# A change to a kernel

A Trainium2 kernel in Tile. Each change is traced through the code before it is run; then its result is given, and at the end why.

## The inputs

From the reference program:

~~~python
D_MODEL = 1024
BATCH = 1
SEQ = 2048
DEPTH = 1
CHUNK = 64
D_MIX = D_MODEL
D_SSM = D_MIX // 2
D_ATT = D_MIX - D_SSM
SSM_GROUP = 16
N_SSM_GROUPS = D_SSM // SSM_GROUP
SSM_STATE = 64
HEAD_DIM = 64
N_HEADS = D_ATT // HEAD_DIM
LEFT_CHUNKS = 8
BAND = (LEFT_CHUNKS + 1) * CHUNK
MAX_REL = 128
D_FF = -(-8 * D_MODEL // (3 * 256)) * 256
D_IN = D_SSM + 3 * D_ATT
EPS = 1e-6
DT_MIN = 1e-3
DT_MAX = 1e-1
kernel_name = "hymba_s5_chunked_attention_block"
_drawn_inputs = setup_inputs
def setup_inputs(seed: int = 0) -> dict:
    key = jax.random.key(seed)
    ks = jax.random.split(key, 24)
    f32 = jnp.float32
    L, G, P, H = DEPTH, N_SSM_GROUPS, SSM_STATE, SSM_GROUP
    def nrm(k, shape, scale):
        return jax.random.normal(k, shape, f32) * scale
    def gain(k, n):
        return 1.0 + 0.05 * jax.random.normal(k, (L, n), f32)
    lam_re = -0.5 + 0.01 * jax.random.normal(ks[3], (L, G, P), f32)
    lam_im = math.pi * jnp.arange(P, dtype=f32)[None, None, :] + 0.01 * jax.random.normal(ks[4], (L, G, P), f32)
    log_dt = jax.random.uniform(ks[5], (L, G), f32, math.log(DT_MIN), math.log(DT_MAX))
    return {
        "x": jax.random.normal(ks[0], (BATCH, SEQ, D_MODEL), f32),
        "norm_mix_g": gain(ks[1], D_MODEL),
        "w_in": nrm(ks[2], (L, D_MODEL, D_IN), D_MODEL ** -0.5),
        "ssm_lam_re": lam_re,
        "ssm_lam_im": lam_im,
        "ssm_log_dt": log_dt,
        "ssm_b_re": nrm(ks[6], (L, G, P, H), (2.0 * H) ** -0.5),
        "ssm_b_im": nrm(ks[7], (L, G, P, H), (2.0 * H) ** -0.5),
        "ssm_c_re": nrm(ks[8], (L, G, H, P), (2.0 * P) ** -0.5),
        "ssm_c_im": nrm(ks[9], (L, G, H, P), (2.0 * P) ** -0.5),
        "ssm_d": nrm(ks[10], (L, G, H), 1.0),
        "ssm_w_glu": nrm(ks[11], (L, D_SSM, D_SSM), D_SSM ** -0.5),
        "ssm_b_glu": nrm(ks[12], (L, D_SSM), 0.02),
        "attn_rel_bias": nrm(ks[13], (L, N_HEADS, 2 * MAX_REL + 1), 0.5),
        "norm_ssm_out_g": gain(ks[14], D_SSM),
        "norm_att_out_g": gain(ks[15], D_ATT),
        "w_out": nrm(ks[16], (L, D_MIX, D_MODEL), D_MIX ** -0.5),
        "norm_ffn_g": gain(ks[17], D_MODEL),
        "w_gate": nrm(ks[18], (L, D_MODEL, D_FF), D_MODEL ** -0.5),
        "w_up": nrm(ks[19], (L, D_MODEL, D_FF), D_MODEL ** -0.5),
        "w_down": nrm(ks[20], (L, D_FF, D_MODEL), D_FF ** -0.5),
        "norm_final_g": 1.0 + 0.05 * jax.random.normal(ks[21], (D_MODEL,), f32),
    }
def setup_inputs(seed=0):
    import zlib
    import numpy as np
    out = dict(_drawn_inputs(seed))
    spreads = {}
    factors = {'ssm_lam_re': 200.0,
     'ssm_b_glu': 8.0,
     'ssm_lam_im': 35.184,
     'ssm_log_dt': 40.232,
     'ssm_b_re': 49.168,
     'ssm_b_im': 49.328,
     'ssm_c_re': 49.432,
     'ssm_c_im': 49.312}
    for name, (base, spread) in spreads.items():
        noise = np.random.default_rng([zlib.crc32(name.encode()), seed]).standard_normal(out[name].shape)
        drawn = base * np.exp(spread * noise) if base else spread * noise
        out[name] = __import__('jax').numpy.asarray(drawn.astype(out[name].dtype))
    for name, factor in factors.items():
        out[name] = (out[name] * factor).astype(out[name].dtype)
    return out
~~~

## The kernel

This version passes the check below. Parts that the changes do not touch are left out, as marked.

~~~python
import math
from contextlib import ExitStack
from itertools import chain, cycle, islice
import concourse.bass as bass
import concourse.tile as tile
from concourse import mybir
from concourse.masks import make_identity
F32 = mybir.dt.float32
F32R = mybir.dt.float32r
I32 = mybir.dt.int32
AF = mybir.ActivationFunctionType
ALU = mybir.AluOpType
AX = mybir.AxisListType
P = 128
SEQ, D = 2048, 1024
KT = D // P
DS = 512
NG, CH, NS = 32, 16, 64
NPR = NG // 2
L = 8
NC = SEQ // L
GB, GP = 4, 2
H, HD = 8, 64
SB = 512
NSB = SEQ // SB
# ... lines 26 to 30 left out
NSMALL = 100
# ... lines 32 to 48 left out
CUT = -8, -2, 2, 7, 13, 19, 24
CUTL = -8, -2, 2, 7, 13, 19, 23
ORDER = "sptf"
PINA = True
YL = 8
YX = 9
X1B = 6
TAIL = (0, 512), (512, 256), (768, 256)
MAGIC = 12582912.0
F2 = NF // 2
SB_, CB_, GB_ = 5, 5, 10
# ... lines 60 to 66 stand in the diff
class Ordered:
    def __init__(self, tc):
        self.tc = tc
    def matmul(self, *a, **b):
        return self.tc.keep_in_program_order(self.tc.nc.tensor.matmul(*a, **b))
    def transpose(self, *a, **b):
        return self.tc.keep_in_program_order(self.tc.nc.tensor.transpose(*a, **b))
class K:
    def __init__(self, tc, io):
        self.tc, self.nc, self.io = tc, tc.nc, io
        self.n = 0
        self.te = Ordered(tc)
        self.ta = self.te if PINA else tc.nc.tensor
    def t(self, pool, tag, shape, dt=F32, **kw):
        self.n += 1
        return pool.tile(list(shape), dt, tag=tag, name=f"{tag}_{self.n}", **kw)
def f32(ap):
    return ap.bitcast(F32)
def newton(k, pool, ps, n, w):
    V = k.nc.vector
    v, f, y, o = (k.t(pool, t, [P, w], bufs=2) for t in ("nv", "nf", "ny", "no"))
    V.tensor_scalar(v[:], ps, 1.0 / n, EPS, op0=ALU.mult, op1=ALU.add)
    V.tensor_copy(f[:], v[:].bitcast(I32))
    V.tensor_scalar(f[:], f[:], -0.5, 1597463007.0, op0=ALU.mult, op1=ALU.add)
    V.tensor_copy(y[:].bitcast(I32), f[:])
    V.tensor_scalar(v[:], v[:], -0.5, None, op0=ALU.mult)
    for a, b in ((y, o), (o, y), (y, o)):
        V.tensor_tensor(f[:], a[:], a[:], op=ALU.mult)
        V.tensor_tensor(f[:], f[:], v[:], op=ALU.mult)
        V.scalar_tensor_tensor(b[:], f[:], 1.5, a[:], op0=ALU.add, op1=ALU.mult)
    return o
def tok_sums(k, te, ps, c, sq):
    for i in range(4):
        te.matmul(ps[:, c + i : c + i + 1], sq[:, i * P : (i + 1) * P], k.ones[:], start=True, stop=True)
def spread(k, te, pb, o, c):
    for i in range(4):
        te.matmul(pb[:, i * P : (i + 1) * P], o[:, c + i : c + i + 1].to_broadcast([P, P]), k.ident[:], start=True, stop=True)
def rstd_steps(k, te, psum, pool, tag, sq, n, out, **kw):
    nt = out.shape[-1] // P
    ps = k.t(psum, *tag, **kw)
    sqs = sq if isinstance(sq, list) else [sq]
    for i in range(nt):
        for m, sq in enumerate(sqs):
            te.matmul(ps[:, i : i + 1], sq[:, i * P : (i + 1) * P], k.ones[:], start=m == 0, stop=m == len(sqs) - 1)
    with k.tc.high_priority():
        o = newton(k, pool, ps[:, :nt], n, nt)
    yield
    pb = k.t(psum, *tag, **kw)
    for i in range(nt):
        te.matmul(pb[:, i * P : (i + 1) * P], o[:, i : i + 1].to_broadcast([P, P]), k.ident[:], start=True, stop=True)
    k.nc.scalar.copy(out, pb[:, : nt * P])
    yield
def mm3(te, out, whi, wlo, xhi, xlo, first, last, **kw):
    te.matmul(out, whi, xhi, start=first, stop=False, **kw)
    te.matmul(out, whi, xlo, start=False, stop=False, **kw)
    te.matmul(out, wlo, xhi, start=False, stop=last, **kw)
def split(k, hi, lo, raw, lo_eng=None):
    nc = k.nc
    return nc.scalar.copy(hi, raw), (lo_eng or nc.gpsimd).tensor_tensor(lo, raw, f32(hi), op=ALU.subtract)
def ssm_prologue(k, ident, S):
    tc, nc, io = k.tc, k.nc, k.io
    V = nc.vector
    with tc.tile_pool(name="pro", bufs=1) as p:
        lr, li, ld = (k.t(p, n, [P, NPR]) for n in ("lr", "li", "ld"))
        nc.gpsimd.dma_start(lr[:], io["lam_re"])
        nc.gpsimd.dma_start(li[:], io["lam_im"])
# ... lines 133 to 139 left out
        ddt = k.t(p, "ddt", [CH, NG])
# ... lines 141 to 143 left out
        small = k.t(p, "small", [P, NSMALL, NPR])
# ... lines 145 to 223 left out
        def cmul(our, oui, xr, xi, yr, yi, shape, neg=False, eng=V, tag="cm"):
# ... lines 225 to 227 left out
            def v(m):
                a = k.t(p, tag + m, [P, w])[:, :n]
                if len(shape) == 3:
                    return a.rearrange("p (a b c) -> p a b c", a=shape[0], b=shape[1])
                return a.rearrange("p (a b) -> p a b", a=shape[0])
            for out, op, y1, y2 in ((our, ops[0], yr, yi), (oui, ops[1], yi, yr)):
                t1, t2 = v("1"), v("2")
                ins = eng.tensor_tensor(t1, xr, y1, op=ALU.mult)
                if n > 256:
                    k.tc.keep_in_program_order(ins)
# ... lines 238 to 244 stand in the diff
                    k.te.transpose(ps[:, c, :], wt[c][:, q].rearrange("p j c -> p (j c)"), ident[:])
                nc.scalar.copy(bst[:, 2 * q : 2 * q + 2].rearrange("p g c n -> p c g n"), ps[:, :2].rearrange("p c (g n) -> p c g n", g=2))
                if q % 2:
                    yield
            nc.gpsimd.dma_start(S["bst"][b_], bst.rearrange("p g c n -> p (g c n)"))
        bbr, bbi = k.t(p, "bbr", [P, NPR, CH]), k.t(p, "bbi", [P, NPR, CH])
        def bc(a, n):
            return a.unsqueeze(2).to_broadcast([P, NPR, n])
        cmul(bbr[:], bbi[:], bc(fr[:], CH), bc(fi[:], CH), br[:], bi[:], [NPR, CH])
        pr, pi = k.t(p, "pr", [P, NPR, 9]), k.t(p, "pi", [P, NPR, 9])
        V.memset(pr[:, :, 0:1], 1.0)
        V.memset(pi[:, :, 0:1], 0.0)
        V.tensor_copy(pr[:, :, 1:2], ar[:].unsqueeze(2))
        V.tensor_copy(pi[:, :, 1:2], ai[:].unsqueeze(2))
        def extend(tr, ti, base, n, **kw):
            def b(a):
                return a[:, :, base : base + 1].to_broadcast([P, NPR, n])
            o = 1 if tr.shape[2] == 9 else 0
            cmul(tr[:, :, base + 1 : base + 1 + n], ti[:, :, base + 1 : base + 1 + n],
                 tr[:, :, o : o + n], ti[:, :, o : o + n], b(tr), b(ti), [NPR, n], **kw)
        extend(pr, pi, 1, 1)
        extend(pr, pi, 2, 2)
        extend(pr, pi, 4, 4)
        def pc(a, qs, n):
            return a[:, qs, :n].unsqueeze(3).to_broadcast([P, 4, n, CH])
        def rc(a, qs):
# ... lines 271 to 282 stand in the diff
            cmul(vt[0], vt[1], pc(pr, qs, 9), pc(pi, qs, 9), cc(cr, qs, 9), cc(ci, qs, 9), [4, 9, CH], neg=True)
            for g2 in range(2):
# ... lines 285 to 296 stand in the diff
        k.tc.keep_in_program_order(G.tensor_copy(a8[:, 0, :, 0:1], pr[:, :, 8:9]))
        G.tensor_copy(a8[:, 1, :, 0:1], pi[:, :, 8:9])
        for b_ in (0, 1, 3):
            extend(a8[:, 0], a8[:, 1], b_, b_ + 1, **kw)
        G.tensor_copy(a8[:, :, :, 8:9], a8[:, :, :, 7:8])
        for b_ in (0, 1, 3):
            extend(a8[:, 0, :, 8:], a8[:, 1, :, 8:], b_, b_ + 1, **kw)
# ... lines 304 to 336 stand in the diff
    tc, nc, io = k.tc, k.nc, k.io
    with ExitStack() as cx:
# ... lines 339 to 344 stand in the diff
        wh, wl = k.t(p1, "wuh", [P, KT, DS], F32R), k.t(p1, "wul", [P, KT, DS], F32R)
        te = k.te
        X, ST, pbs = {}, {}, {}
        def halves(t):
            return [t[:, :SB], t[:, SB:]]
        def operands(b):
            if b % 2 == 0:
                ts = [k.t(aw, f"{n}{q}", [P, SB], F32R)[:] for q in range(KT) for n in ("hi", "lo")]
            else:
                ts = []
                for _ in range(2):
                    ts += halves(k.t(aw, "raw", [P, 1024], F32R, bufs=2)[:])
                w = k.t(aw, "w", [P, 2, 1024], F32R, bufs=WB)
                ts += halves(w[:, 0]) + halves(w[:, 1])
                ts += [k.t(aw, "xt", [P, SB], F32R, bufs=XB)[:] for _ in range(2)]
                ts += [k.t(aw, f"{n}{q}x", [P, SB], F32R)[:] for q in range(DB) for n in ("hi", "lo")]
            return list(zip(ts[::2], ts[1::2]))
        def prep(b, each=None):
            X[b] = operands(b)
            for q in range(KT):
                if each:
                    if q % 2 == 0:
                        xn = next(xns)
                    raw = xn[:, q % 2 * DS : q % 2 * DS + DS]
                    nc.sync.dma_start(raw, io["w_u"][q * P : (q + 1) * P, :])
                    nc.scalar.copy(wh[:, q, :], raw)
                    nc.vector.tensor_tensor(wl[:, q, :], raw, f32(wh[:, q, :]), op=ALU.subtract)
                xt = k.t(p3, "xt", [P, SB])
                nc.sync.dma_start(xt[:], io["xp"][q * P : (q + 1) * P, b * SB : (b + 1) * SB])
# ... lines 374 to 392 stand in the diff
            return a.rearrange("p (j c) -> p j c", j=L)
        def spread_(b):
            ps = k.t(psum2, "pp", [P, SB])
            spread(k, te, ps, ST[b], 0)
            rsn = S["rsn"][:, b * SB : (b + 1) * SB]
            if b == 0:
                nc.scalar.copy(rsn, ps[:])
                pbs[b] = cj(rsn)
            else:
                pb = k.t(p1, "pb", [P, SB])
                nc.scalar.copy(pb[:], ps[:])
                nc.scalar.copy(cj(rsn), jc(pb[:]))
                pbs[b] = jc(pb[:])
        def evac(b, f, ps):
            us = k.t(p3, "us", [P, L, NC // NSB])
            nc.vector.tensor_tensor(us[:], (jc if b else cj)(ps[:]), pbs[b], op=ALU.mult)
            nc.gpsimd.dma_start(S["u"][f * P : (f + 1) * P, b], us[:])
        def group(b, f, pf=False):
            ps = k.t(k.pfs, "pf", [P, SB]) if pf else k.t(psum, "ps", [P, SB])
            for q in range(KT):
                mm(b, f, ps, q)
            return ps
        def finish(b, pss):
            with tc.high_priority():
                spread_(b)
                for f in range(4):
                    evac(b, f, pss[f])
        def long(n):
            for _ in range(n):
                next(pro)
        pro = ssm_prologue(k, ident, S)
        next(pro)
        held = [k.t(psum, "ps", [P, SB]) for _ in range(4)]
        def first(q):
            for f in range(4):
                mm(BLOCKS[0], f, held[f], q)
        xs = [k.t(aw, "w", [P, 2, 1024], bufs=WB) for _ in range(2)]
        xns = cycle([x[:, m] for x in xs for m in range(2)])
        prep(BLOCKS[0], first)
        with tc.high_priority(offset=-LATER):
            next(pro)
        sums(BLOCKS[0])
        for n in range(1, NSB):
# ... lines 436 to 462 stand in the diff
    U = k.t(p, "U", [P, GB, NC])
    def load(out, in_):
        ins = nc.sync.dma_start(out, in_)
        if b == 0:
            k.tc.keep_in_program_order(ins)
    for j in range(L):
        load(U[j * CH : (j + 1) * CH].rearrange("c g (n t) -> c g n t", n=NSB), S["u"].rearrange("(c g) n j t -> c g n j t", c=CH)[:, GB * b : GB * b + GB, :, j])
    gs = slice(GB * b, GB * b + GB)
    bst = k.t(p, "Bst", [P, GB, P])
    load(bst[:].rearrange("p g m -> p (g m)"), S["bst"][b // 2][:, (b % 2) * GB * P : (b % 2 + 1) * GB * P])
    tm = k.t(p, "Tm", [P, GB, P])
    for i in range(L):
        load(tm[i * CH : (i + 1) * CH], S["kt"].rearrange("c g a m -> c g (a m)")[:, gs, P - CH * i : 2 * P - CH * i])
    vm = k.t(p, "Vm", [P, GB, P])
    load(vm[:], S["v"].rearrange("q g c n m -> (c n) (q g) m")[:, gs, CH:])
    for _ in range(YL):
        yield
    X = k.t(p, "X", [P, 2, GP, NC])
    for q in range(GP):
        ps = k.t(psum, "pj", [P, 2, NC], bufs=2)
        for g2 in range(2):
            k.ta.matmul(ps[:, g2, :], bst[:, 2 * q + g2, :], U[:, 2 * q + g2, :], start=True, stop=True)
        for g2 in range(2):
            for c in range(2):
                nc.scalar.copy(X[g2 * NS : (g2 + 1) * NS, c, q, :], ps[c * NS : (c + 1) * NS, g2, :])
        yield
    a8 = S["a8"]
    qs = slice(GP * b, GP * b + GP)
    Xk = X[:].rearrange("p r q (k s) -> p r q k s", s=8)
    Xe = Xk[:, :, :, :, 7].rearrange("p r q (a b) -> p r q a b", b=8)
    def step(dst, src, e, n):
        ar = a8[:, 0, qs, (0, 7, 15)[e]].unsqueeze(1).to_broadcast([P, 2, GP]).unsqueeze(3).to_broadcast([P, 2, GP, n])
        aw = S["sw"][:, e, :, qs].unsqueeze(3).to_broadcast([P, 2, GP, n])
        t = k.t(p, "st1", [P, 2, GP, NC // 8])
        t2 = k.t(p, "st2", [P, 2, GP, NC // 8])
        eng.tensor_tensor(t[:, :, :, :n], src, ar, op=ALU.mult)
        eng.tensor_tensor(t2[:, :, :, :n], src[:, ::-1], aw, op=ALU.mult)
        eng.tensor_tensor(dst, dst, t[:, :, :, :n], op=ALU.add)
        eng.tensor_tensor(dst, dst, t2[:, :, :, :n], op=ALU.add)
    def carry(dst, end, i0, n):
        for c in range(2):
            for e in range(2):
                t = k.t(p, "fx", [P, GP, NC // 8, 7])[:, :, :n]
                pw = a8[:, c if e == 0 else 1 - c, qs, i0 : i0 + 7].unsqueeze(2).to_broadcast([P, GP, n, 7])
                eng.tensor_tensor(t, end[:, e].unsqueeze(3).to_broadcast([P, GP, n, 7]), pw, op=ALU.mult)
# ... lines 508 to 512 left out
    for b_ in range(1, 8):
        step(Xe[:, :, :, :, b_], Xe[:, :, :, :, b_ - 1], 1, 4)
# ... lines 515 to 525 left out
    for g2 in range(2):
        for c in range(2):
            eng.dma_start(XGv[c * NS : (c + 1) * NS, :, g2, 1:], X[g2 * NS : (g2 + 1) * NS, c, :, : NC - 1])
    for _ in range(YX):
# ... lines 530 to 532 left out
        ps = k.t(psum, "pj", [P, 2, NC], bufs=2)
        for g2 in range(2):
# ... lines 535 to 559 left out
def att_phase(k, ident, S, aw, x0, roots):
    tc, nc, io, pfs = k.tc, k.nc, k.io, k.pfs
    with ExitStack() as cx:
        hT, vts, qk, keep = {0: tuple(zip(*x0))}, {}, {}, {}
# ... lines 564 to 578 left out
        def hT_unit(sb, q0=0, q1=KT):
# ... lines 580 to 588 left out
            for q in range(q0, q1):
                yield
                load(q + 2)
                xt = xts[q]
# ... lines 593 to 598 left out
        def qk_unit(sb, pr):
# ... lines 600 to 611 left out
            pss = []
            for c in range(2):
                if c == 0 or not both:
                    cc = range(2) if both else (c,)
                    pss += [k.t(pfs, "pf", [P, 512]) for _ in cc]
                    for q in range(KT):
                        cs = slice(q * P, (q + 1) * P)
                        for m in cc:
                            wh, wl = ws[m]
                            mm3(k.ta, pss[m][:], wh[:, cs], wl[:, cs], hi[q], lo[q], q == 0, q == KT - 1)
# ... lines 622 to 625 left out
                ps = pss[c]
                if sb == 0:
                    t = k.t(aa, "yt", [P, SB]) if pr else k.t(aw, "xt", [P, SB], bufs=XB)
                    nc.vector.tensor_tensor(t[:], ps[:], S["rsn"][:, :SB], op=ALU.mult)
                    ps = t
                for hh in range(2):
                    q2h, q2l, k2 = ts[hh]
                    a = slice(hh * 64, hh * 64 + 64)
                    o = slice(64 - hh * 64, 128 - hh * 64)
# ... lines 635 to 639 left out
                    else:
                        nc.scalar.copy(k2[a, -SB:], ps[a, :])
                        nc.vector.tensor_tensor(k2[o, -SB:], ps[a, :], f32(k2[a, -SB:]), op=ALU.subtract)
                        if sb < NSB - 1:
# ... lines 644 to 646 left out
        def v_unit(sb, fh):
            ws = [load_w(sb, 8 + 2 * r + fh) for r in range(2)]
            yield
            for i in range(4):
                vts[4 * sb + i, fh] = k.t(pv, f"v{fh}", [P, H // 2, 2 * HD], F32R)
            hi, lo = hT[sb]
            for i in range(4):
                ps = k.t(pfs, "pf", [P, 256])
                ic = slice(i * P, (i + 1) * P)
                for q in range(KT):
                    cs = slice((q % 4) * 256, (q % 4 + 1) * 256)
# ... lines 658 to 665 left out
                        keep_w(8 + 2 * r + fh)
                vt = vts[4 * sb + i, fh]
                pv3 = ps[:].rearrange("p (h d) -> p h d", h=4)
                if sb == 0:
                    r = roots()[:, i : i + 1]
                    nc.scalar.activation(vt[:, :, :HD], pv3, AF.Copy, scale=r)
                    nc.vector.scalar_tensor_tensor(vt[:, :, HD:], pv3, r, f32(vt[:, :, :HD]), op0=ALU.mult, op1=ALU.subtract)
                else:
                    nc.scalar.copy(vt[:, :, :HD], pv3)
                    nc.vector.tensor_tensor(vt[:, :, HD:], pv3, f32(vt[:, :, :HD]), op=ALU.subtract)
                yield
# ... lines 677 to 687 stand in the diff
            if qp == 0:
                hd = st_head[sb, h] = Head()
                hd.nb = nbs.pop(h) if nbs else load_nb(h)
                hd.s = {}
                hd.p = None
            hd = st_head[sb, h]
            if qp == 2 and (sb, h) < (NSB - 1, H - 1):
                nbs[(h + 1) % H] = load_nb((h + 1) % H)
            q2h, q2l, k2 = qk[sb, pr][hh]
            k0 = max(qp, 4) if sb == 0 else qp
# ... lines 698 to 700 left out
            ps = k.t(psum2, "sc", [P, 2, 512])
            for c in range(nch):
                c0 = k0 * P + c * half + k2.shape[1] - 2 * SB
                cols = slice(c0, c0 + half)
                for n, q2 in ((0, q2h), (1, q2l)):
                    k.ta.matmul(ps[:, c, :half], q2[:, qp * P : (qp + 1) * P], k2[:, cols], start=n == 0, stop=n == 1)
            s = k.t(aa, "s", [P, 640], bufs=3)
            mn = k.t(aa, "mn", [P, 1], bufs=4)
            if (hh, qp) == (0, 0):
                sums[sb, pr] = k.t(aa, "sm", [P, 2, 4], bufs=3)
            nc.vector.tensor_tensor_reduce(
                s[:, :nk].rearrange("p (a b) -> p a b", a=nch), ps[:, :nch, :half],
                hd.nb[:, nk - 1 :: -1].rearrange("p (a b) -> p a b", a=nch), 1.0, 3e38, ALU.add, ALU.min, mn[:])
            nc.scalar.activation(s[:, :nk], s[:, :nk], AF.Exp, bias=mn[:], scale=-1.0, accum_out=sums[sb, pr][:, hh, qp : qp + 1])
            hd.s[qp] = s, k0
        def transp(st):
            sb, pr, hh, qp = st
            hd = st_head[sb, 2 * pr + hh]
            if qp == 0:
                hd.p = k.t(aa, "pth", [P, 5, 4, P], F32R), k.t(aa, "ptl", [P, 5, 4, P], F32R)
# ... lines 721 to 723 left out
            for kb in range(k0, qp + 5):
                k.ta.transpose(pt[:, kb % 5, :], s[:, (kb - k0) * P : (kb - k0 + 1) * P], ident[:])
            runs = [(0, 5)] if sb else ([(4, 5)] if qp == 0 else [(4, 5), (0, qp)])
            for a, b in runs:
                nc.scalar.copy(pth[:, a:b, qp, :], pt[:, a:b, :])
                nc.vector.tensor_tensor(ptl[:, a:b, qp, :], pt[:, a:b, :], f32(pth[:, a:b, qp, :]), op=ALU.subtract)
        def pv_head(st):
            sb, pr, hh, _ = st
            h = 2 * pr + hh
            pth, ptl = st_head[sb, h].p
            if hh == 0:
                yas[sb, pr] = k.t(aa, "ya", [P, SB])
            if hh == 1:
                rs = k.t(aa, "rs", [P, 2, 4], bufs=2)
                nc.vector.reciprocal(rs[:], sums[sb, pr][:])
                rb = rbs[sb, pr] = k.t(aa, "rb", [P, 4, 2, HD])
                nc.scalar.copy(rb[:], rs[:].rearrange("p h i -> p i h").unsqueeze(3).to_broadcast([P, 4, 2, HD]))
# ... lines 741 to 743 left out
            for n, kb in enumerate(kbs):
                a, b = max(0, kb - 4), min(3, kb) + 1
                vt = vts[4 * (sb - 1) + kb, h // 4][:, h % 4, :]
                for m, px in ((0, pth), (1, ptl)):
                    k.ta.matmul(yp[:, a * P : b * P], vt, px[:, kb % 5, a:b, :].rearrange("p a b -> p (a b)"),
                                     start=n == 0 and m == 0, stop=n == len(kbs) - 1 and m == 1)
            yt = k.t(aa, "yt", [P, SB])
            nc.scalar.copy(yt[:64], yp[64:128, :])
            nc.vector.tensor_tensor(ya[hh * 64 : hh * 64 + 64, :], yp[0:64, :], yt[:64], op=ALU.add)
        def pv_scale(st):
            sb, pr, _, _ = st
            ya, rb = yas[sb, pr], rbs.pop((sb, pr))
            pb = k.t(psum, "pj", [P, 512], bufs=2)
            for i in range(4):
                k.ta.matmul(pb[:, i * P : (i + 1) * P], rb[:, i].rearrange("p h d -> p (h d)"), ident[:], start=True, stop=True)
            nc.vector.tensor_tensor(ya[:], ya[:], pb[:], op=ALU.mult)
            nc.sync.dma_start(S["ya"][sb, pr * P : (pr + 1) * P, :], ya[:])
        st_head, yas, sums, rbs = {}, {}, {}, {}
        steps = [(sb, pr, hh, qp) for sb in range(NSB) for pr in range(4) for hh in range(2) for qp in range(4)]
        first = qk_unit(0, 0)
        next(first)
        pro = yield
        pps = k.pro_psum = tc.alloc_tile_pool(name="apro", bufs=6, space=bass.MemoryType.PSUM, reuse_waits="tile")
        next(pro)
        for n, _ in enumerate(first):
            for _ in range(PRO[n]):
                next(pro, None)
        v0 = v_unit(0, 0)
        next(v0)
        for _ in pro:
            pass
# ... lines 775 to 780 stand in the diff
        units = []
        for sb in range(NSB):
            g0 = sb * 32
            C = CUT if sb < NSB - 1 else CUTL
            if sb > 0:
                if DB:
                    units.append(Unit(hT_unit(sb, 0, DB), 2 + DB, g0 + HTA[0], g0 + HTA[1], 2))
                units += [Unit(hT_unit(sb, DB), 2 + KT - DB, g0 + HTS[0], g0 + HTS[1], HTP), Unit(qk_unit(sb, 0), QK_N, g0 + C[0], g0 + C[1], 3, light=LIGHT)]
            units.append(Unit(v_unit(sb, 0), V_N, g0 + C[1], g0 + C[2], 2, light=LIGHT) if sb else Unit(v0, V_N, *V0, done=1))
            units += [ Unit(qk_unit(sb, 1), QK_N, g0 + C[2], g0 + C[3], 2, light=LIGHT),
                      Unit(qk_unit(sb, 2), QK_N, g0 + C[3], g0 + C[4], 2, light=LIGHT), Unit(v_unit(sb, 1), V_N, g0 + C[4], g0 + C[5], 2, light=LIGHT),
                      Unit(qk_unit(sb, 3), QK_N, g0 + C[5], g0 + C[6], 2, light=LIGHT)]
        for b in range(NG // GB):
            units.append(Unit(ssm_unit(k, sp, psum, S, b, k.ssm_eng), SSM_N, 2 + int(SW * b), 2 + int(SW * (b + 1)), light=SL))
        N = len(steps)
        for s in range(N + LAG + 2):
            if s == OPEN:
                aw.release()
                mix = mix_phase(k, S, lambda: k.t(pfs, "pf", [P, 512]))
# ... lines 800 to 817 left out
def mix_phase(k, S, bank):
    tc, nc, io = k.tc, k.nc, k.io
    te = k.te
    with ExitStack() as cx:
        rx = ExitStack()
        my = rx.enter_context(tc.tile_pool(name="my", reuse_waits="tile", bufs=1, side="right"))
        mz = rx.enter_context(tc.tile_pool(name="mz", reuse_waits="tile", bufs=1, side="right"))
        gs, ga, bg = (k.t(mz, n, [P, 4]) for n in ("gs", "ga", "bg"))
        nc.sync.dma_start(gs[:], io["g_ssm"])
        nc.sync.dma_start(ga[:], io["g_att"])
        nc.sync.dma_start(bg[:], io["b_glu"])
        BIG = ("big", [P, 1024])
        W, Wg = {}, {}
        def load_wg():
            for q in range(4):
                wgh, wgl = Wg[q] = k.t(my, f"wgh{q}", [P, DS], F32R), k.t(my, f"wgl{q}", [P, DS], F32R)
                raw = k.t(mz, "sg", [P, DS], bufs=SGB)
                nc.sync.dma_start(raw[:], io["w_glu"][q * P : (q + 1) * P, :])
                split(k, wgh[:], wgl[:], raw[:], nc.vector)
        def load_wo(n, pool, tag, **kw):
            raw = k.t(pool, tag, [P, 1024], **kw)
            nc.sync.dma_start(raw[:], io["w_out"][QS[n] * P : (QS[n] + 1) * P, :])
            return raw
        def split_wo(raws):
            for n, q in enumerate(QS):
                W[q] = k.t(mx, f"woh{q}", [P, D], F32R), k.t(mx, f"wol{q}", [P, D], F32R)
                raw = raws[n] if n < len(raws) else load_wo(n, wr, "xt")
                split(k, W[q][0][:], W[q][1][:], raw[:], nc.vector if n % 2 else nc.gpsimd)
        def squares(src):
            sq = k.t(mz, "sq", [P, SB], bufs=2)
# ... lines 848 to 858 left out
        def load(sb, one=False):
# ... lines 860 to 881 left out
        def glu(b, bank, late=False):
# ... lines 883 to 925 left out
        def w_out(sb, b, i):
# ... lines 927 to 929 left out
            rows = slice(i * P, (i + 2) * P)
            xt = k.t(wr, "xt", [P, 1024], bufs=2)
# ... lines 932 to 966 left out
        mw = rx.enter_context(tc.tile_pool(name="mw", reuse_waits="tile", bufs=2, side="right"))
        wr = rx.enter_context(tc.tile_pool(name="wr", reuse_waits="tile", bufs=2, side="right"))
# ... lines 969 to 971 left out
        for _ in range(PY):
            yield
        for n, _ in enumerate(glu(b, bank, True)):
# ... lines 975 to 982 left out
        for _ in range(PZ):
# ... lines 984 to 988 left out
        for n, _ in enumerate(glu(nxt, bk, True)):
# ... lines 990 to 999 left out
        for sb in range(NSB):
# ... lines 1001 to 1014 left out
            for n in range(4):
# ... lines 1016 to 1028 left out
                if (sb, n) == (NSB - 1, 1):
                    rx.close()
                    k.ga1 = tc.alloc_tile_pool(name="ga1", reuse_waits="tile", bufs=1, side="right")
                    k.gr = tc.alloc_tile_pool(name="gr", reuse_waits="tile", bufs=2, side="right")
                    wr = cx.enter_context(tc.tile_pool(name="wr2", reuse_waits="tile", bufs=2, side="right"))
# ... lines 1034 to 1052 left out
def weight_steps(k, S, tile, tile1):
    nc = k.nc
    V = nc.vector
# ... lines 1056 to 1074 left out
    def second(f):
        a11, _, a12, _, s1 = st.pop(f)
# ... lines 1077 to 1083 left out
def pre_steps(k, S, hf, tile, deep, tile1=None):
    nc = k.nc
    V = nc.vector
# ... lines 1087 to 1104 left out
        V.tensor_tensor(t, b12, b11, op=ALU.subtract)
        put(q, T1, t)
        V.tensor_tensor(b12, b22, b12, op=ALU.subtract)
# ... lines 1108 to 1111 left out
        V.tensor_tensor(b22, b22, t, op=ALU.subtract)
        put(q, T2, b22)
        V.tensor_tensor(b21, b21, b22, op=ALU.subtract)
# ... lines 1115 to 1133 left out
def gate_up_phase(k, S):
    tc, nc, io = k.tc, k.nc, k.io
    V, te = nc.vector, k.te
    with ExitStack() as cx:
        ga = cx.enter_context(tc.tile_pool(name="ga", reuse_waits="tile", bufs=1, side="right"))
        gp = cx.enter_context(tc.tile_pool(name="gp", reuse_waits="tile", bufs=4))
        g2 = cx.enter_context(tc.tile_pool(name="g2", reuse_waits="tile", bufs=2))
        gb = cx.enter_context(tc.tile_pool(name="gb", reuse_waits="tile", bufs=1))
        psum = {n: cx.enter_context(tc.tile_pool(name=f"gps{n}", bufs=b, space=bass.MemoryType.PSUM, reuse_waits="tile")) for n, b in (("W", 2), ("X", 3), ("Y", 3))}
# ... lines 1143 to 1194 left out
        before = None
        tiles = (lambda: k.t(gp, "px", [P, 512])), (lambda: k.t(gb, "S", [P, 512], bufs=SB_))
        pre = chain(pre_steps(k, S, 1, tiles[0], False, tiles[1]), weight_steps(k, S, *tiles))
        for hf in range(2):
            hT = build(k, S, 1, k.ga1, EARLY) if hf else k.hT
            hT.update(build(k, S, hf, ga, LATE))
            for f in range(F2):
                gs = {}
# ... lines 1203 to 1247 left out
def down_phase(k, S):
    tc, nc, io = k.tc, k.nc, k.io
    V, te = nc.vector, k.te
    with ExitStack() as cx:
        fa = cx.enter_context(tc.tile_pool(name="fa", reuse_waits="tile", bufs=1))
        a0, r1, r2, a1 = (cx.enter_context(tc.tile_pool(name=n, reuse_waits="tile", bufs=b, side="right")) for n, b in (("a0", 1), ("r1", 4), ("r2", 6), ("a1", 1)))
        ring = cycle((r1,) * 4 + (r2,) * 6)
        dx, dy = (cx.enter_context(tc.tile_pool(name=n, bufs=4, space=bass.MemoryType.PSUM, reuse_waits="tile")) for n in ("dx", "dy"))
        def bank(pool):
            return k.t(pool, "ps", [P, 512])
        def operand(src, lo_eng, early=False):
# ... lines 1259 to 1265 left out
        def group(hf, f0, g, acc, early):
            fs = slice(f0, f0 + g)
            x, y = [bank(dx) for _ in range(4)], None
            for n, on_x, first, r, c in ((B11, 1, 1, 0, 0), (T1, 0, 1, 1, 1), (T2, 1, 0, 0, 1), (B22, 0, 0, 0, 1), (T3, 1, 0, 1, 1), (B21, 0, 1, 0, 0), (T4, 1, 0, 1, 0)):
                h = operand(S["hq"][hf, fs, n], V, early and n in (B11, T1))
                w = operand(S["wc"][fs, n], None, early and n in (B11, T1))
                if n == B11 and f0 == 0:
                    load_acc(hf, acc)
                if not on_x and first:
                    y = [bank(dy) for _ in range(4)]
                for i, ps in enumerate(x if on_x else y):
                    for f in range(g):
                        ic = slice(i * P, (i + 1) * P)
                        mm3(te, ps[:], w[0][:, f, ic], w[1][:, f, ic], h[0][:, f], h[1][:, f], first == 1 and f == 0, f == g - 1, skip_group_check=True)
                    a = acc[i + 4 * r][:, c * 512 : (c + 1) * 512]
                    V.tensor_tensor(a, a, ps[:], op=ALU.add)
# ... lines 1282 to 1286 left out
        def down(hs, ds, tiles, acc, t0, tn, end):
            pss = [bank(dy if tiles[0] else dx) for _ in tiles]
# ... lines 1289 to 1296 left out
        class End:
            def __init__(self, hf, acc, t0, tn):
                self.acc, self.n, self.ts, self.out = acc, tn, slice(t0, t0 + tn), slice(hf * HALF + t0, hf * HALF + t0 + tn)
                self.sa = []
            def square(self, i):
                n, m = self.n, (i + 1) % 2 if self.n <= 256 and i > 1 else 0
                if i == 0 or i == 1 and n <= 256:
                    self.sa.append(k.t(fa, "sb", [P, 256]) if i else k.t(k.mf, "sa", [P, 512], bufs=2))
                    nc.scalar.activation(self.sa[i][:, :n], self.acc[i][:, self.ts], AF.Square)
                else:
                    t = k.t(fa, "sg", [P, 512], bufs=2)
                    nc.scalar.activation(t[:, :n], self.acc[i][:, self.ts], AF.Square)
                    (nc.gpsimd if m else nc.vector).tensor_tensor(self.sa[m][:, :n], self.sa[m][:, :n], t[:, :n], op=ALU.add)
            def sums(self):
                self.rs = k.t(fa, "rs", [P, 512])
                self.r = rstd_steps(k, k.te, dy, fa, ("ps", [P, 512]), self.sa, D, self.rs[:, : self.n])
                next(self.r)
                for i in ON_POOL:
                    v = self.acc[i][:, self.ts]
                    nc.scalar.activation(v, v, AF.Copy, scale=k.go[:, i : i + 1])
            def products(self):
                next(self.r)
                for i, a in enumerate(self.acc):
# ... lines 1320 to 1324 left out
                    nc.sync.dma_start(io["out"][i * P : (i + 1) * P, self.out], a[:, self.ts])
        ends = []
        for hf in range(2):
            acc = []
            f0 = 0
            for n, g in enumerate(DGROUPS[hf]):
                group(hf, f0, g, acc, (hf, n) == (0, 0))
                f0 += g
                if n in (0, 1):
                    for e in ends:
                        (e.sums, e.products)[n]()
# ... lines 1336 to 1342 left out
        for t0, tn in TAIL:
            if t0 == 512:
                last.sums()
            e = End(1, acc, t0, tn)
            for i in (0, 4):
                down(hs, ds, range(i, i + 4), acc, t0, tn, e)
                if t0 > 512 and i == 0:
                    last.sums()
# ... lines 1351 to 1353 left out
        last.sums()
        last.products()
def block_kernel(tc, io, phases="pusamf"):
    nc = tc.nc
    k = K(tc, io)
    k.ssm_eng, k.wlo_eng = nc.gpsimd, nc.vector
    with ExitStack() as cx:
        dram = cx.enter_context(tc.tile_pool(name="dram", bufs=1, space=bass.MemoryType.DRAM))
        cp = cx.enter_context(tc.tile_pool(name="const", bufs=1))
        k.t(cx.enter_context(tc.tile_pool(name="edge", bufs=1, side="right")), "edge", [P, 56])
        def pp():
            return tc.tile_pool(name="psum", bufs=4, space=bass.MemoryType.PSUM, reuse_waits="tile")
# ... lines 1366 to 1376 stand in the diff
        ident = k.t(cp, "ident", [P, P])
        make_identity(nc, ident)
        k.ident = ident
        k.ones = k.t(cp, "ones", [P, 1])
        nc.vector.memset(k.ones[:], 1.0)
        k.gm, k.gf, k.go = (k.t(cp, n, [P, KT]) for n in ("g_mix", "g_ffn", "g_final"))
        for n, g in (("g_mix", k.gm), ("g_ffn", k.gf), ("g_final", k.go)):
            nc.sync.dma_start(g[:], io[n])
        S["rsn"] = k.t(cp, "rsn", [P, SEQ])
        with tc.tile_pool(name="nbp", bufs=1) as p:
            nbt = k.t(p, "nbt", [H, 768])
            nc.sync.dma_start(nbt[:], io["rel_bias"])
            nc.vector.tensor_scalar(nbt[:], nbt[:], -1.0, None, op0=ALU.mult)
            nc.sync.dma_start(S["nb"][:], nbt[:])
# ... lines 1391 to 1396 stand in the diff
                for _ in att:
                    pass
        with tc.tile_pool(name="mf", reuse_waits="tile", bufs=1) as mf:
            with pp() as psum, tc.tile_pool(name="mx", reuse_waits="tile", bufs=1) as mx:
                k.psum, k.mf, k.mx = psum, mf, mx
                for _ in mix:
                    pass
            gate_up_phase(k, S)
            down_phase(k, S)
    return k
def layout(inputs):
    import numpy as np
    a = {n: np.ascontiguousarray(v) for n, v in inputs.items()}
    def pairs(v):
        return np.ascontiguousarray(v.reshape(NPR, 2, NS, -1).transpose(1, 2, 0, 3).reshape(P, NPR, -1))
    def cols(v):
        return np.ascontiguousarray(v.reshape(-1, P).T)
    def blocks(v, r, c):
        v = v.reshape(v.shape[0] // r, r // P, P, -1, c).transpose(0, 3, 2, 1, 4)
        return v.reshape(-1, P, r // P * c)
# ... lines 1417 to 1423 stand in the diff
        "g_ssm": cols(a["norm_ssm_out_g"][0]), "g_att": cols(a["norm_att_out_g"][0]), "b_glu": cols(a["ssm_b_glu"][0]),
        "lam_re": pairs(a["ssm_lam_re"][0])[:, :, 0], "lam_im": pairs(a["ssm_lam_im"][0])[:, :, 0],
        "log_dt": pairs(np.repeat(a["ssm_log_dt"][0][:, None], NS, 1))[:, :, 0],
        "b_re": pairs(a["ssm_b_re"][0]), "b_im": pairs(a["ssm_b_im"][0]),
        "c_re": pairs(a["ssm_c_re"][0].transpose(0, 2, 1)), "c_im": pairs(a["ssm_c_im"][0].transpose(0, 2, 1)),
        "ssm_d": a["ssm_d"][0].T,
        "rel_bias": np.pad(a["attn_rel_bias"][0][:, ::-1], ((0, 0), (0, 511)), mode="edge"),
    }
    return {n: np.ascontiguousarray(v) for n, v in r.items()}
def kernel(**inputs):
# ... lines 1434 to 1437 left out
    arrays, io = {}, {}
    for name, a in layout(inputs).items():
        arrays[f"in_{name}"] = a
        io[name] = nc.dram_tensor(f"in_{name}", a.shape, mybir.dt.from_np(a.dtype), kind="ExternalInput").ap()
    io["out"] = nc.dram_tensor("out", (D, SEQ), F32, kind="ExternalOutput").ap()
    with tile.TileContext(nc) as tc:
        block_kernel(tc, io)
    r = run_bass_kernel_spmd(nc, [arrays], core_ids=[0])
    return np.ascontiguousarray(r.results[0]["out"].T)[None]
~~~

## The check

Each version is built for the chip and then run in the instruction-level simulator with its race detector on. The run must end, and the outputs must be finite and agree with the reference within bounds. A version can fail by a data race, a semaphore race, a deadlock, NaN or inf, wrong values, a read of memory that it has not written, or a refusal by the build. The simulator fills memory that was never written with NaN and refuses most reads of bytes that still belong to an earlier tile. Tile gives a tile its slot at its first write; tiles of one tag take their slots in the order in which the code first writes them, while other ready work may be reordered; a deadlock over slots is found when the kernel is built.

## Change 1, to the kernel above

~~~diff
--- before.py
+++ after.py
@@ -60,7 +60,8 @@
 DG = 3
 DGROUPS = (3, 3, 3, 2), (3, 3, 3)
 LATER = 230
-LONG = 1, 3, 2
+VO, WI, TA = range(3)
+LONGS = ((VO, 0),), ((VO, 1),), ((TA, 0), (VO, 2)), ((TA, 1), (VO, 3)), ((TA, 2), (WI, 0)), ((TA, 3), (WI, 1)), ((WI, 2),), ((WI, 3),)
 BLOCKS = 1, 2, 3, 0
 FBANKS = (), (0, 1), (2, 3), ()
 TAILF = 9, 10, 20, 21
@@ -238,7 +239,7 @@
                 eng.tensor_tensor(t2, xi, y2, op=ALU.mult)
                 eng.tensor_tensor(out, t1, t2, op=op)
         def transposes(b_, wt):
-            bst = k.t(p, "v" if b_ > 1 else "vg", [P, 9 if b_ > 1 else 8, 2, NS], bufs=2)[:, :8]
+            bst = (k.t(p, "v", [P, 9, 2, NS], bufs=2) if b_ < 2 else k.t(p, ("bc", "small")[b_ - 2], [P, 8, 2, NS]))[:, :8]
             for q in range(4):
                 ps = k.t(k.pro_psum, "pp", [P, 512])[:].rearrange("p (a b) -> p a b", a=4)
                 for c in range(2):
@@ -271,12 +272,28 @@
             return a[:, qs, L - 1 :: -1].unsqueeze(3).to_broadcast([P, 4, L, CH])
         def cc(a, qs, n):
             return a[:, qs].unsqueeze(2).to_broadcast([P, 4, n, CH])
-        for g2 in range(2):
-            for c, bt in ((0, bbr), (1, bbi)):
-                nc.gpsimd.dma_start(S["bb"][:, g2, c].rearrange("q n m -> n q m"), bt[g2 * NS : (g2 + 1) * NS])
+        dm = k.t(p, "dm", [CH, NG, CH])
+        V.tensor_tensor(dm[:], ident[:CH, :CH].unsqueeze(1).to_broadcast([CH, NG, CH]),
+                        ddt[:].unsqueeze(2).to_broadcast([CH, NG, CH]), op=ALU.mult)
         yield
-        wts = []
+        kt = k.t(p, "kt", [CH, 8, P], bufs=2)
+        nc.gpsimd.memset(kt[:], 0.0)
         for b_ in range(4):
+            nc.gpsimd.dma_start(S["kt"][:, 8 * b_ : 8 * b_ + 8, 0], kt[:])
+        vts, wts = [], []
+        def taps(b_):
+            kt = k.t(p, "kt", [CH, 8, P], bufs=2)
+            gs = slice(8 * b_, 8 * b_ + 8)
+            for g0 in (0, 4):
+                ps = k.t(k.pro_psum, "pp", [P, 512])[:].rearrange("p (a b) -> p a b", a=4)
+                for g in range(g0, g0 + 4):
+                    rows = slice(g % 2 * NS, (g % 2 + 1) * NS)
+                    for c, bt in enumerate((bbr, bbi)):
+                        k.te.matmul(ps[:CH, g - g0, :], bt[rows, 4 * b_ + g // 2, :], vts[b_][c][rows, g // 2, :L, :].rearrange("p k c -> p (k c)"), start=c == 0, stop=c == 1)
+                nc.scalar.copy(kt[:, g0 : g0 + 4, :], ps[:CH])
+            V.tensor_tensor(kt[:, :, :CH], kt[:, :, :CH], dm[:, gs], op=ALU.add)
+            nc.gpsimd.dma_start(S["kt"][:, gs, 1], kt[:])
+        def outputs(b_):
             qs = slice(4 * b_, 4 * b_ + 4)
             vp = k.t(p, "v", [P, 2, 4, 9, CH], bufs=2)
             vt = [vp[:, i] for i in range(2)]
@@ -285,12 +302,15 @@
                 for c in range(2):
                     nc.gpsimd.dma_start(S["v"][qs, g2, c].rearrange("q n m -> n q m"),
                                       vt[c][g2 * NS : (g2 + 1) * NS].rearrange("n q k c -> n q (k c)"))
-            yield
-        for b_ in range(4):
+            vts.append(vt)
+        def inputs(b_):
             qs = slice(4 * b_, 4 * b_ + 4)
             wt = [k.t(p, f"wt{i}", [P, 4, L, CH], bufs=4) for i in range(2)]
             cmul(wt[0][:], wt[1][:], rc(pr, qs), rc(pi, qs), cc(bbr, qs, L), cc(bbi, qs, L), [4, L, CH])
             wts.append(wt)
+        for make in LONGS:
+            for m, b_ in make:
+                (outputs, inputs, taps)[m](b_)
             yield
         a8 = S["a8"]
         G, kw = nc.gpsimd, dict(eng=nc.gpsimd, tag="cp")
@@ -304,33 +324,7 @@
         for n, e in enumerate((0, 7, 15)):
             G.tensor_scalar(S["sw"][:, n, 0, :], a8[:, 1, :, e], -1.0, None, op0=ALU.mult)
             G.tensor_copy(S["sw"][:, n, 1, :], a8[:, 1, :, e])
-        kt = k.t(p, "kt", [CH, 8, P], bufs=2)
-        nc.gpsimd.memset(kt[:], 0.0)
-        for b_ in range(4):
-            nc.gpsimd.dma_start(S["kt"][:, 8 * b_ : 8 * b_ + 8, 0], kt[:])
-        bb = k.t(p, "bbg", [P, NG, CH])
-        nc.sync.dma_start(bb[:], S["bb"].rearrange("q g c n m -> (c n) (q g) m"))
-        dm = k.t(p, "cm1", [P, 576])[:CH, : NG * CH].rearrange("c (g m) -> c g m", g=NG)
-        V.tensor_tensor(dm, ident[:CH, :CH].unsqueeze(1).to_broadcast([CH, NG, CH]),
-                        ddt[:].unsqueeze(2).to_broadcast([CH, NG, CH]), op=ALU.mult)
-        vgs = []
-        for b_ in range(4):
-            vgs.append(k.t(p, "vg", [P, 8, P], bufs=2)[:] if b_ < 2 else k.t(p, "v", [P, 9, P], bufs=2)[:, :8])
-            nc.sync.dma_start(vgs[b_], S["v"].rearrange("q g c n m -> (c n) (q g) m")[:, 8 * b_ : 8 * b_ + 8, :P])
-        for b_ in range(4):
-            gs = slice(8 * b_, 8 * b_ + 8)
-            vg = vgs[b_]
-            kt = k.t(p, "kt", [CH, 8, P], bufs=2) if b_ < 2 else k.t(p, ("bc", "small")[b_ - 2], [CH, 8, P])
-            if b_ == 0:
-                yield
-            for g0 in (0, 4):
-                ps = k.t(k.pro_psum, "pp", [P, 512])[:].rearrange("p (a b) -> p a b", a=4)
-                for g in range(4):
-                    k.te.matmul(ps[:CH, g, :], bb[:, 8 * b_ + g0 + g, :], vg[:, g0 + g, :], start=True, stop=True)
-                nc.scalar.copy(kt[:, g0 : g0 + 4, :], ps[:CH])
-                yield
-            V.tensor_tensor(kt[:, :, :CH], kt[:, :, :CH], dm[:, gs], op=ALU.add)
-            nc.gpsimd.dma_start(S["kt"][:, gs, 1], kt[:])
+        yield
         for b_ in range(4):
             yield from transposes(b_, wts[b_])
 def u_phase(k, ident, S, aw):
@@ -339,6 +333,7 @@
         p1 = cx.enter_context(tc.tile_pool(name="u1", side="right", bufs=1))
         p2 = cx.enter_context(tc.tile_pool(name="u2", side="right", bufs=2))
         p3 = cx.enter_context(tc.tile_pool(name="u3", side="right", bufs=4))
+        p4 = cx.enter_context(tc.tile_pool(name="u4", side="right", bufs=2))
         psum = cx.enter_context(tc.tile_pool(name="ups", bufs=4, space=bass.MemoryType.PSUM, reuse_waits="tile"))
         psum2 = cx.enter_context(tc.tile_pool(name="ups2", bufs=2, space=bass.MemoryType.PSUM, reuse_waits="tile"))
         k.pro_psum = psum2
@@ -374,19 +369,22 @@
                 hi, lo = X[b][q]
                 nc.scalar.activation(hi, xt[:], AF.Copy, scale=k.gm[:, q : q + 1])
                 nc.vector.scalar_tensor_tensor(lo, xt[:], k.gm[:, q : q + 1], f32(hi), op0=ALU.mult, op1=ALU.subtract)
+                sq = k.t(p4, "sq" if q else "sa", [P, SB])
+                nc.scalar.activation(sq[:], xt[:], AF.Square)
+                if q:
+                    nc.gpsimd.tensor_tensor(ST[b][:], ST[b][:], sq[:], op=ALU.add)
+                else:
+                    ST[b] = sq
                 if each:
                     each(q)
-            ST[b] = ss = k.t(p2, "ss", [P, 4])
-            for i in range(4):
-                xn = next(xns)
-                nc.sync.dma_start(xn, io["x"][b * SB + i * P : b * SB + (i + 1) * P])
-                nc.scalar.activation(xn, xn, AF.Square, accum_out=ss[:, i : i + 1])
         def mm(b, f, ps, q):
             fs = slice(f * P, (f + 1) * P)
             mm3(te, ps[:], wh[:, q, fs], wl[:, q, fs], *X[b][q], q == 0, q == KT - 1)
         def sums(b):
+            ps = k.t(psum2, "pp", [P, SB])
+            tok_sums(k, te, ps, 0, ST[b])
             with tc.high_priority():
-                ST[b] = newton(k, p2 if b else aw, ST[b][:], D, 4)
+                ST[b] = newton(k, p2 if b else aw, ps[:, :4], D, 4)
         def cj(a):
             return a.rearrange("p (c j) -> p j c", j=L)
         def jc(a):
@@ -436,27 +434,35 @@
             last, b = BLOCKS[n - 1 : n + 1]
             prep(b)
             if n == 1:
-                corner = k.t(p1, "corner", [64, 64])
-                nc.gpsimd.memset(corner[:], 1e30)
-                nc.sync.dma_start(S["nbm"][:], bass.AP(S["nb"].tensor, S["nb"].offset + 1, [[768, H], [1, P], [1, 640]]))
-            if n == 3:
-                for m in range(2):
-                    corners = nc.sync.dma_start(S["nbm"][:, m * 64 : m * 64 + 64, m * 576 : m * 576 + 64].rearrange("h p c -> p h c"), corner[:].unsqueeze(1).to_broadcast([64, H, 64]))
-                    tc.keep_in_program_order(corners)
+                bias_corners(k, S["nba"])
+                bias_rows(k, S, 0, S["nba"])
             pf = FBANKS[n]
             now = [group(b, 0, 0 in pf)]
             finish(last, held)
-            long(LONG[n - 1])
+            long(1)
             if n == NSB - 1:
                 att = att_phase(k, ident, S, aw, X[b], lambda: ST[b])
                 next(att)
-                long(1)
-            now += [group(b, f, f in pf) for f in (1, 2)]
-            sums(b)
+            for f in (1, 2):
+                now.append(group(b, f, f in pf))
+                if n > 1:
+                    long(1)
+            if n == NSB - 1:
+                sums(b)
             held = now + [group(b, 3, 3 in pf)]
+            if n < NSB - 1:
+                sums(b)
         finish(b, held)
-        long(7 - sum(LONG))
+        long(1)
     return pro, att
+def bias_corners(k, nb):
+    for m in range(2):
+        k.nc.gpsimd.memset(nb[m * 64 : m * 64 + 64, m * 576 : m * 576 + 64], 1e30)
+def bias_rows(k, S, h, nb):
+    src = bass.AP(S["nb"].tensor, S["nb"].offset + h * 768 + 65, [[1, 64], [1, 576]])
+    k.nc.sync.dma_start(nb[:64, 64:], src)
+    k.nc.sync.dma_start(nb[64:, :576], src)
+    return nb
 def ssm_unit(k, p, psum, S, b, eng):
     nc = k.nc
     F = GB * CH
@@ -677,11 +683,9 @@
         V_N = 1 + 4 * 4
         class Head:
             pass
-        nbs = {}
+        nbs = {0: S["nba"]}
         def load_nb(h):
-            nb = k.t(aa, "nb", [P, 640], bufs=2)
-            nc.sync.dma_start(nb[:], S["nbm"][h])
-            return nb
+            return bias_rows(k, S, h, nbt[h % 2])
         def scores(st):
             sb, pr, hh, qp = st
             h = 2 * pr + hh
@@ -775,6 +779,8 @@
         pps.release()
         pv = cx.enter_context(tc.tile_pool(name="av", reuse_waits="tile", bufs=8))
         aa = cx.enter_context(tc.tile_pool(name="aa", reuse_waits="tile", bufs=1))
+        nbt = S["nba"], k.t(aa, "nbb", [P, 640])
+        bias_corners(k, nbt[1])
         sp = tc.alloc_tile_pool(name="ssm", reuse_waits="tile", bufs=1)
         psum = cx.enter_context(tc.tile_pool(name="aps", bufs=1, space=bass.MemoryType.PSUM, reuse_waits="tile"))
         psum2 = cx.enter_context(tc.tile_pool(name="aps2", bufs=1, space=bass.MemoryType.PSUM, reuse_waits="tile"))
@@ -1366,11 +1372,11 @@
         S = {
             "u": k.t(dram, "u", [DS, NSB, L, NC // NSB]), "y": k.t(dram, "y", [DS, L, NC]),
             "ya": k.t(dram, "ya_s", [NSB, DS, SB]), "x1": k.t(dram, "x1", [D, SEQ]),
-            "k": k.t(dram, "ks", [2, H, P, SB]), "nbm": k.t(dram, "nbms", [H, P, 640]), "nb": k.t(dram, "nbs", [H, 768]),
+            "k": k.t(dram, "ks", [2, H, P, SB]), "nb": k.t(dram, "nbs", [H, 768]),
             "bst": k.t(dram, "bsts", [4, P, 8 * P]), "v": k.t(dram, "vs", [NPR, 2, 2, NS, 9 * CH]),
             "hc": k.t(dram, "hc", [2, 7, P, 4, 512]), "h": k.t(dram, "hs", [4, P, HALF]), "ws": k.t(dram, "wss", [12, P, 2, 1024]),
             "hq": k.t(dram, "hq", [2, F2, 7, P, 512]), "wc": k.t(dram, "wc", [F2, 7, P, 512]), "wt": k.t(dram, "wt", [4, P, HALF]),
-            "bb": k.t(dram, "bbs", [NPR, 2, 2, NS, CH]), "kt": k.t(dram, "kts", [CH, NG, 2, P]),
+            "kt": k.t(dram, "kts", [CH, NG, 2, P]),
         }
         k.psum = None
         k.names = {n: a.tensor.name for n, a in S.items()}
@@ -1391,6 +1397,7 @@
         with tc.tile_pool(name="powers", bufs=1) as p:
             S["a8"] = k.t(p, "a8", [P, 2, NPR, 16])
             S["sw"] = k.t(p, "sw", [P, 3, 2, NPR])
+            S["nba"] = k.t(p, "nba", [P, 640])
             with tc.tile_pool(name="apf", bufs=2, space=bass.MemoryType.PSUM, reuse_waits="tile") as k.pfs:
                 pro, att = u_phase(k, ident, S, tc.alloc_tile_pool(name="aw", reuse_waits="tile", bufs=1, side="right"))
                 mix = att.send(pro)
@@ -1417,7 +1424,7 @@
     x = a["x"][0].copy()
     x[SB:] = x[SB:].reshape(-1, SB // L, L, D).transpose(0, 2, 1, 3).reshape(-1, D)
     r = {
-        "x": x, "xt": a["x"][0].T, "xp": x.T, "w_u": a["w_in"][0][:, :DS].reshape(D, NG, CH).transpose(0, 2, 1).reshape(D, DS),
+        "xt": a["x"][0].T, "xp": x.T, "w_u": a["w_in"][0][:, :DS].reshape(D, NG, CH).transpose(0, 2, 1).reshape(D, DS),
         "w_qk": blocks(a["w_in"][0][:, DS : 3 * DS], D, P), "w_v": blocks(a["w_in"][0][:, 3 * DS :], D // 2, 256), "w_glu": a["ssm_w_glu"][0], "w_out": a["w_out"][0],
         "w_gate": blocks(a["w_gate"][0], D, P), "w_up": blocks(a["w_up"][0], D, P), "w_down": a["w_down"][0],
         "g_mix": cols(a["norm_mix_g"][0]), "g_ffn": cols(a["norm_ffn_g"][0]), "g_final": cols(a["norm_final_g"]),
~~~

### Trace

1. The diff, in order.
- `LONG` becomes `LONGS`: eight entries over `VO`, `WI`, `TA`.
- `transposes`: `bst` for b_ 0 and 1 takes tag "v"; for 2 and 3 it takes "bc" and "small".
- Prologue: the `S["bb"]` stores, `bbg` and "vg" go. `dm` gets its own tag. The zero `kt` is stored earlier. `taps` multiplies `bbr`/`bbi` and `vts` directly in "pp" banks.
- `u_phase`: pool `u4` ("sa", "sq"). Squares of `xt` are added on GpSimd, and `tok_sums` goes into "pp". The `x` input goes.
- Bias: `nbm` and `corner` go. `nba` ("powers") and `nbb` ("aa") are filled by `bias_corners` and `bias_rows`.
- The `long` calls are redistributed, and `sums` moves after group 3 for n < 3.

2. Yield count. The old nexts were 2 + 1 + 3 + 2 + 1 + 1 = 10. The printed old yields before the `kt` stage are 1 + 4 + 4 = 9, so one yield lies in the omitted lines. The new nexts are 2, then n=1: 1, n=2: 1+2, n=3: 1+2, end: 1, again 10. The new yields are the hidden one, the one after the zero stores, and eight of `LONGS`, also 10. All taps therefore run with `k.pro_psum = psum2`. The next after `att.send` runs the `a8` part up to the new bare `yield`, and the transposes run in `apro`. No call reaches a released PSUM pool.

3. Slots of "v" (two). VO0 takes slot 0 and VO1 slot 1. `((TA, 0), (VO, 2))` reads v0 before v2 claims slot 0, and `((TA, 1), (VO, 3))` does likewise for slot 1. TA2 and TA3 follow. `bst` for b_ 0 and 1 needs 9·2·64 = 1152 floats, equal to 2·4·9·16. Each claimant's predecessor has its last reader earlier in code, so no slot cycle appears.

4. Slots of "kt": the zeros take slot 0, taps 0 slot 1, taps 1 slot 0 after the four zero stores, then 1 and 0. Half 0 of `S["kt"]` comes from zeros and half 1 from taps; the `tm` load still finds both. "small" holds 1600 floats against 1024 needed. "bc" previously held a tile of the same free size.

5. Are the tap values right? The old contraction ran over (c n), 128 rows, for group 8b+g. Now q = 4b + g//2, rows (g%2)·64 to +64, and c is accumulated by `start=c == 0, stop=c == 1`. `:L` of 9 by 16 is a contiguous 128-float run. The arithmetic matches, and each accumulation group finishes before the next `start` in its bank.

6. PSUM placement of the taps. For g0 = 0, one "pp" tile of 512 floats is exactly one 2 KiB bank. The issue order is:
- g=0: rows 0:64, `ps[:16, 0, :]`, two matmuls.
- g=1: rows 64:128, `ps[:16, 1, :]`, two matmuls.
- g=2 returns to rows 0:64, g=3 to 64:128.

Both operands start at partition 0 or 64, so the row tile is 0 or 64. Every output starts at partition 0 of the same bank, in quadrant 0. Is PE queue order enough here? The Trainium skill's PSUM page says that different row tiles may not access the same PSUM bank at the same time and that software must synchronize them; two such writes into one bank and quadrant were measured to raise the collision error at 4 or more columns. These have 128. The TensorE page says matmuls in distinct row groups run concurrently, starting about 4 ns apart.

7. Does something separate g=0's last matmul from g=1's first? `Ordered.matmul` only returns `keep_in_program_order(...)`, which fixes issue order. No other engine touches `ps` between them; the sole reader, `nc.scalar.copy(kt[:, g0 : g0 + 4, :], ps[:CH])`, follows all eight. Tile's same-bank serialization covers pairs of different engines; two TensorE instructions get queue order alone, expressly insufficient across row tiles. Distinct columns do not help, since the conflict is by bank and quadrant. The removed code used all 128 rows of `bb` and `vg`, so it had a single row tile. This suspicion stays open as a fault, met first in TA0 (n=2) and repeated in every tap.

8. Squares. For q=0, `ST[b] = sq` takes "sa". For q=1 to 7, "sq" rotates over two slots and GpSimd adds SBUF to SBUF. `tok_sums` contracts 128 partitions against `ones`, giving `ps[:, :4]` per token, the old `ss` layout; the `xp` columns have the same permutation as the removed `x` rows. These matmuls use all 128 rows, and `newton` reads one PSUM tensor on VectorE, which is legal. "sa" for the next block waits at most on the block two earlier, already summed.

9. `ST` timing: for n=1 and 2, `sums(b)` follows group 3, and `finish(last, held)` uses it only in the next trip. For n=3, `sums(0)` precedes the final `finish`. `roots` reads `ST[b]` later still. This closes.

10. Bias. Old element (p, c) was `nb[1+p+c]`. New `nb[p, 64+j]` and `nb[64+p, j]` both take `65+p+j`, which agrees. The corner blocks are rows 0–63, columns 0–63 and rows 64–127, columns 576–639. The greatest offset is 65+63+575 = 703 of 768. Head h+1 loads into `nbt[(h+1) % 2]` after head h-1's scores were issued, so Tile tracks that overwrite; H = 8 keeps parity over sb. `nba` outlives `att` inside "powers".

11. Space: the prologue loses 8 KiB of "vg" and 2 KiB of `bbg` and gains 2 KiB of `dm`. `u4` adds 8 KiB, `nba` 2.5 KiB, and `corner` frees 0.25 KiB. Net growth is about 2.25 KiB; the total cannot be formed from the printed lines.

12. Weighing. Counts, slots, values and bias all close. The fault is step 6: alternating row tiles 0 and 64 writing one bank with queue order only, on every schedule. Nothing earlier fails in the printed lines. Whether the detector models concurrent row tiles is the remaining doubt. The forecast is a PSUM bank conflict between TensorE writes in `taps`.

Verdict before the run: it fails with a data race (chance of passing: 38 in 100).

### Result

The version failed with a data race.

~~~text
PsumBankConflict: PSUM bank conflict (core 0): PE WRITE(pp_188_901) and the earlier PE WRITE(pp_188_901) both use PSUM bank 6, partitions 0-31, and nothing orders them: the earlier instruction is PE instruction #258 and engine PE is only synchronized with PE instructions through #204. PSUM collision: two Tensor Engine matmuls from different row tiles (stationary operands at SBUF partitions 0 and 64, tiling mode 64x32) write the same PSUM bank quadrant (partitions 0-15 and 0-15) without ordering. The PE array runs different row tiles of one tiling mode concurrently; on trn2 this is NRT error 1004 (PSUM_COLLISION) at 4 or more fp32 columns per matmul and silently wrong sums at 1-2 columns.
Prior Instruction I-903 :  PE Matmult out=[dt.float32@pp_188_901_set:[[512, 16], [1, 128]]] in=[dt.float32@v_134_636_set+576:[[1152, 64], [1, 128]], dt.float32@bbi_69_438_set:[[256, 64], [1, 16]]] start_tensor_calc=False stop_tensor_calc=True tile_size=(64, 32) tile_position=(0, 0) 
Current Instruction I-904 :  PE Matmult out=[dt.float32@pp_188_901_set+128:[[512, 16], [1, 128]]] in=[dt.float32@v_134_636_set+73728:[[1152, 64], [1, 128]], dt.float32@bbr_68_437_set+16384:[[256, 64], [1, 16]]] start_tensor_calc=True stop_tensor_calc=False tile_size=(64, 32) tile_position=(64, 0) 
~~~

## Trying a fix

Steps 6 and 7 found this. I-903 is the last matmul of g=0, tile position (0, 0), imaginary part; I-904 is the first of g=1, position (64, 0), 128 floats further in `pp_188_901`. Each row tile needs its own bank, which grouping by parity supplies.

~~~diff
--- before.py
+++ after.py
@@ -285,11 +285,11 @@
             kt = k.t(p, "kt", [CH, 8, P], bufs=2)
             gs = slice(8 * b_, 8 * b_ + 8)
-            for g0 in (0, 4):
+            for g0 in range(2):
                 ps = k.t(k.pro_psum, "pp", [P, 512])[:].rearrange("p (a b) -> p a b", a=4)
-                for g in range(g0, g0 + 4):
+                for g in range(g0, 8, 2):
                     rows = slice(g % 2 * NS, (g % 2 + 1) * NS)
                     for c, bt in enumerate((bbr, bbi)):
-                        k.te.matmul(ps[:CH, g - g0, :], bt[rows, 4 * b_ + g // 2, :], vts[b_][c][rows, g // 2, :L, :].rearrange("p k c -> p (k c)"), start=c == 0, stop=c == 1)
-                nc.scalar.copy(kt[:, g0 : g0 + 4, :], ps[:CH])
+                        k.te.matmul(ps[:CH, g // 2, :], bt[rows, 4 * b_ + g // 2, :], vts[b_][c][rows, g // 2, :L, :].rearrange("p k c -> p (k c)"), start=c == 0, stop=c == 1)
+                nc.scalar.copy(kt[:].rearrange("c (q g) m -> c g q m", g=2)[:, g0], ps[:CH])
             V.tensor_tensor(kt[:, :, :CH], kt[:, :, :CH], dm[:, gs], op=ALU.add)
             nc.gpsimd.dma_start(S["kt"][:, gs, 1], kt[:])
~~~

Each "pp" tile now holds four groups of one parity, so only one row tile writes its bank; a later tile in that slot waits for the copy. There are still two tiles of 512 floats and one copy each per `taps` call, so slots and space are unchanged. The copy now writes alternate groups of `kt`, and q = g // 2 matches the source index. The remaining risk is a fault in the bias or prologue tiles that the stopped run had not reached. Chance of passing: 80 in 100.

The patched version passed the check.

The pass confirms that one parity per "pp" tile clears the conflict in all four `taps` calls; the version was not run on a chip. The patch cures the fault: the number of tiles and copies and the accumulation order within each group stay as they were, no wait is added, and nothing of the change is given up. A bank of its own is not the only way to keep the rule: a wait between the two row tiles would also do. The printed lines show no other place to mend. The bias, squares and slot hunks passed with it, untested alone.

## Why change 1 failed

The deciding rule, in the Trainium skill's PSUM page, is that software must keep different row tiles from writing one bank at the same time. Before the change the taps contracted all 128 rows of `bb` and `vg`, so no second row tile existed.

A chip would meet this fault too: error 1004 was measured at 4 or more columns per matmul, and here there are 128 (this kernel not run on a chip).

The trace in hindsight. Step 6 found the alternating row tiles in one bank, and step 7 showed that nothing but issue order separates them; together they decided the case.

Step 2 puts the second yield after the zero stores, but the diff keeps that `yield` after `dm` and before the zero `kt`, so the zero stores run in the same next as `(VO, 0)`; the count of yields is not changed by this. Step 5 says that each accumulation group finishes before the next `start` in its bank. In the failing version that held for issue order only, as step 7 goes on to show.

Recounted: 10 nexts before and after, 1152 floats for "v", 512 floats per bank, and a greatest bias offset of 703 all hold. The space growth, 2 + 8 + 2.5 - 0.25 - 10, is 2.25 KiB, as step 11 says.

The result settles step 12's doubt: the checker does model concurrent row tiles. The patched version's pass, with the other hunks unchanged, supports the closings on `LONGS`, squares and bias in the simulator.

Step 2 inferred one yield in left-out lines. The printed counts do not force it, but with it or without it all taps run before `att.send`. Step 4 took the free size of "bc" from the old `kt` tile that used it.

To carry over. When matmuls use only part of the array's rows, as when a full 128-row contraction is split into partition halves, check that matmuls from different row tiles of one tiling mode never write the same PSUM bank and quadrant without a wait or an explicit drain between them; program order on TensorE and disjoint columns do not suffice.
